# A change to a kernel

A Trainium2 kernel in raw Bass. Each change is traced through the code before it is run; then its result is given, and at the end why.

## The inputs

From the reference program:

~~~python
D_MODEL = 1024
BATCH = 1
SEQ = 512
DEPTH = 1
DEC_BATCH = 8
DEC_SEQ = 1
PAST_LEN = 2048
PAGE_SIZE = 128
HEAD_DIM = 64
N_HEADS = D_MODEL // HEAD_DIM
N_KV = 4
HPG = N_HEADS // N_KV
CMP_STRIDE = 16
CMP_BLOCK = 2 * CMP_STRIDE
CMP_HIDDEN = HEAD_DIM
SEL_BLOCK = 64
N_SELECT = 16
WINDOW = 512
Q_BLOCK = 128
S5_WIDTH = D_MODEL // 2
S5_CH = 16
S5_GROUPS = S5_WIDTH // S5_CH
S5_STATE = 64
D_FF = 4 * D_MODEL
D_Q = N_HEADS * HEAD_DIM
D_KV = N_KV * HEAD_DIM
D_IN = D_Q + 6 * D_KV + 3 * N_HEADS + S5_WIDTH + 2 * D_MODEL
SPLITS = [D_Q, D_Q + 6 * D_KV, D_Q + 6 * D_KV + 3 * N_HEADS, D_Q + 6 * D_KV + 3 * N_HEADS + S5_WIDTH]
EPS = 1e-6
NEG = -1e30
FORCE = 1e4
WIN_CACHE = min(WINDOW, PAST_LEN)
N_PAGES = PAST_LEN // PAGE_SIZE
N_PHYS = DEC_BATCH * N_PAGES + max(1, (DEC_BATCH * N_PAGES) // 4)
kernel_name = 'nsa_s5_gated_hybrid_step'
~~~

The reference program's inputs, by name, type and shape:

~~~text
x_prompt: float32 [1, 512, 1024]
x_sample: float32 [8, 1, 1024]
cache_kv_cmp: float32 [160, 128, 2, 4, 64]
cache_kv_slc: float32 [160, 128, 2, 4, 64]
state_kv_win: float32 [8, 512, 2, 4, 64]
state_s5: float32 [8, 32, 64, 2]
page_table: int32 [8, 16]
norm_mix_pre: float32 [1024]
norm_mix_post: float32 [1024]
norm_mlp_pre: float32 [1024]
norm_mlp_post: float32 [1024]
w_in: float32 [1024, 5168]
cmp_pe_k: float32 [32, 64]
cmp_w1_k: float32 [32, 64, 64]
cmp_w2_k: float32 [64, 64]
cmp_pe_v: float32 [32, 64]
cmp_w1_v: float32 [32, 64, 64]
cmp_w2_v: float32 [64, 64]
s5_a_re: float32 [32, 64]
s5_a_im: float32 [32, 64]
s5_log_dt: float32 [32]
s5_b_re: float32 [32, 64, 16]
s5_b_im: float32 [32, 64, 16]
s5_c_re: float32 [32, 16, 64]
s5_c_im: float32 [32, 16, 64]
s5_d: float32 [512]
s5_w_glu: float32 [512, 512]
s5_b_glu: float32 [512]
w_branch_nsa: float32 [1024, 1024]
w_branch_s5: float32 [512, 1024]
w_out: float32 [1024, 1024]
w_mlp_up: float32 [1024, 4096]
w_mlp_down: float32 [4096, 1024]
~~~

## The kernel

This version passes the check below. Parts that the changes do not touch are left out, as marked.

~~~python
from contextlib import ExitStack
import numpy as np
import concourse.bass as bass
from concourse import mybir
ALU = mybir.AluOpType
ACT = mybir.ActivationFunctionType
AX = mybir.AxisListType.X
F32 = mybir.dt.float32
BF16 = mybir.dt.bfloat16
I32 = mybir.dt.int32
P = 128
D = 1024
KD = D // P
T = 512
TT = T // P
NB = 8
NT = T + NB
HALF = NT // 2
PAGE = 128
N_PAGES = 16
N_PHYS = 160
NG, HPG, DH = 4, 4, 64
NH = NG * HPG
KVW = 2 * NG * DH
STRIDE = 16
NCH = N_PAGES * PAGE // STRIDE
NC = NCH - 1
NCP = T // STRIDE - 1
SELB = 64
NSEL = 33
TOPK = 16
WIN = 512
G5, N5, C5 = 32, 64, 16
NST = G5 // 2
FF = 4096
KF = FF // P
EPS = 1e-6
NEG = -1e30
FORCE = 1e4
C_KV = 1024
C_GN = C_KV + 3 * KVW
C_U = C_GN + 3 * NH
C_GM = C_U + 512
TWO_PI = 2.0 * np.pi
RND = 12582912.0
SLOT = 4096
NS = 3
CO_ID = 0
CO_MASK = CO_ID + P
CO_CMASK = CO_MASK + P
CO_ROWV = CO_CMASK + TT * NCP
CO_HSUM = CO_ROWV + TT
CO_HSUMT = CO_HSUM + 32
CO_BM = CO_HSUMT + P
CO_BMT = CO_BM + NB
CO_HM = CO_BMT + P
CO_ROW = CO_HM + NH
CO_GM16 = CO_ROW + 2
CO_N = CO_GM16 + 4 * NB
# ... lines 60 to 98 left out
PLAN = stream_plan()
SLAB = {(k, a): n for n, (k, a, _, _) in enumerate(PLAN)}
def landed_counts(who):
    counts, total = [], [0] * NS
    for n, entry in enumerate(PLAN):
        total[n % NS] += 16 * entry[2 + who]
        counts.append(total[n % NS])
    return counts
LANDED = [landed_counts(0), landed_counts(1)]
# ... lines 108 to 126 left out
HEAD_UNITS, REST_UNITS = projection_units()
N_UNITS_A = len(HEAD_UNITS) + len(REST_UNITS)
KV_TILES = [(c, m) for c in range(3) for m in range(4)]
def build(nc, a):
    with ExitStack() as ctx:
        def sb(name, shape, dt=F32):
            return ctx.enter_context(nc.sbuf_tensor(name, shape, dt))
        def sem(name):
            return ctx.enter_context(nc.semaphore(name))
# ... lines 136 to 142 left out
        hT = sb("hT", [P, KD, NT])
        QO = sb("QO", [P, 2 * KD * NT])
        KVU = sb("KVU", [P, 12 * NT])
        kvs = sb("kvs", [NB, 3 * KVW])
        R = sb("R", [P, 16896])
        stream = sb("stream", [P, NS, SLOT])
        small = sb("small", [P, 1600])
        qT = QO[:, 0:KD * NT].rearrange("p (k t) -> p k t", t=NT)
        oT = QO[:, KD * NT:].rearrange("p (k t) -> p k t", t=NT)
        kT = KVU[:, 0:4 * NT].rearrange("p (k t) -> p k t", t=NT)
        vtm = KVU[:, 4 * NT:4 * NT + 2048].rearrange("p (t c) -> p t c", t=TT)
        uT = KVU[:, 8 * NT:12 * NT].rearrange("p (k t) -> p k t", t=NT)
        ident = consts[:, CO_ID:CO_ID + P]
        used = [0]
        def tiny(n):
            used[0] += n
            assert used[0] <= 1600
            return small[:, used[0] - n:used[0]]
        gT = tiny(2 * KD).rearrange("p (w k) -> p w k", w=2)
        are, aim, ldt = tiny(NST), tiny(NST), tiny(NST)
        dt, mag, ang, ang2, sn, sh, cs = (tiny(NST) for _ in range(7))
        abr, abi, nabi, den, cor, coi, s5t, s5u = (tiny(NST) for _ in range(8))
        ur, ui, tp0, tp1 = (tiny(NST) for _ in range(4))
        ssq, rstd = tiny(5), tiny(5)
        epsb = tiny(1)
        s5d, bglu = tiny(4), tiny(4)
        h0T = tiny(2 * NST * NB).rearrange("p (i r b) -> p i r b", i=NST, r=2)
        buS = tiny(2 * NST * NB).rearrange("p (i r b) -> p i r b", i=NST, r=2)
        hS = tiny(2 * NST * 9).rearrange("p (i r b) -> p i r b", i=NST, r=2)
        sst = tiny(4 * NB).rearrange("p (k b) -> p k b", k=4)
        gtm = tiny(TT * 3 * NH).rearrange("p (t c) -> p t c", t=TT)
        gs8 = tiny(3 * NH)
        gsTs = tiny(NB)
        pos = tiny(1)
        gd = tiny(3)
        dmx, dsm, dinv = tiny(3), tiny(3), tiny(3)
        amx, asm, ainv = tiny(8), tiny(8), tiny(8)
        cmx, csm = tiny(NH), tiny(NH)
        PS = ctx.enter_context(nc.psum_tensor("PS", [P, 8, 512], F32))
        consts_in = sem("consts_in")
# ... lines 183 to 187 left out
        par_in = sem("par_in")
        slab_in = [sem(f"slab_in{i}") for i in range(NS)]
        rows_in = [sem(f"rows_in{i}") for i in range(NS)]
        slab_used = sem("slab_used")
        act_ch = sem("act_ch")
        dve_ch = sem("dve_ch")
        pool_ch = sem("pool_ch")
        masks_ready = sem("masks_ready")
        zero_ready = sem("zero_ready")
        root_ready = sem("root_ready")
        xn_ready = sem("xn_ready")
        xnt_full = sem("xnt_full")
        xnt_free = sem("xnt_free")
        pair_full = sem("pair_full")
        pair_free = sem("pair_free")
        ldt_ready = sem("ldt_ready")
        ang_ready = sem("ang_ready")
        trig_ready = sem("trig_ready")
        unit_ready = sem("unit_ready")
# ... lines 207 to 264 left out
        gain_in = sem("gain_in")
        x2_in = sem("x2_in")
        x1_ready = sem("x1_ready")
# ... lines 268 to 274 left out
        BBT = R[:, 0:4096].rearrange("p (r i c) -> p r i c", r=2, i=NST)
        CCT = R[:, 4096:8192].rearrange("p (r i c) -> p r i c", r=2, i=NST)
        BBP = R[:, 8192:12288].rearrange("p (r i c) -> p r i c", r=2, i=NST)
        CCP = R[:, 12288:16384].rearrange("p (r i c) -> p r i c", r=2, i=NST)
        TAB = R[:, 8192:16384].rearrange("p (s r i t) -> p s r i t", s=2, r=2, i=4)
        WK = R[:, 16384:16896]
        STO = R[0:9, 8192:12288].rearrange("p (i c r) -> p i c r", i=NST, r=2)
# ... lines 282 to 291 left out
        XT = R[:, 0:1536].rearrange("p (s c) -> p s c", s=3)
        w1c = R[:, 1536:3584].rearrange("p (k s h) -> p k s h", k=2, s=8)
        SH = R[:, 3584:4096]
        PRE = R[:, 4096:4608]
        GEL = R[:, 4608:5120]
# ... lines 297 to 300 left out
        ROWSP = R[:, 9824:9824 + 6144].rearrange("p (w g s d) -> p w g s d", w=3, g=4, s=8)
        QP = R[:, 9824:11872].rearrange("p (q b c) -> p q b c", q=2, b=NB)
        SA = R[:, 11872:13921]
        SW = R[:, 13921:14434]
        SC = R[:, 14434:14563]
        IMP = R[0:32, 14564:14697]
        SSEL = R[0:32, 14700:14733]
        SELX = R[:, 14740:14773]
        GH = R[:, 14780:14828]
        CMPA = R[0:32, 14828:15917].rearrange("p (j i) -> p j i", j=NSEL)
        CMPB = R[0:32, 1536:2625].rearrange("p (j i) -> p j i", j=NSEL)
        TIE = R[0:32, 2625:3714].rearrange("p (j i) -> p j i", j=NSEL)
        PTA = R[:, 1536:4096].rearrange("p (g c) -> p g c", c=P)
        PTN = R[0:NB, 4096:4352].rearrange("p (r c) -> p r c", r=2)
        PTC = R[:, 4352:4480]
        PNB = R[:, 4480:4496].rearrange("p (r b) -> p r b", r=2)
        OD = R[0:NH, 9824:11872].rearrange("p (x d) -> p x d", d=DH)
        OE = R[0:NH, 11872:13920].rearrange("p (x d) -> p x d", d=DH)
        OS = R[0:NH, 16160:16672].rearrange("p (b d) -> p b d", d=DH)
        KCZ = R[:, 16672:16796].rearrange("p (q j n) -> p q j n", q=2, j=2)
        KZ = R[:, 0:4096].rearrange("p (j k t) -> p j k t", j=2, k=4)
        PP = R[:, 9824:11872].rearrange("p (s r c) -> p s r c", s=2, r=2)
        PTP = R[:, 11872:13920].rearrange("p (s k c) -> p s k c", s=2, k=2)
        PTPC = R[:, 5216:5728].rearrange("p (s c) -> p s c", s=2)
        PCP = R[:, 14176:14176 + TT * NH * NCP].rearrange("p (t h n) -> p t h n", t=TT, h=NH)
        zT = R[:, 0:4 * NT].rearrange("p (k t) -> p k t", t=NT)
        sgl = R[:, 4 * NT:6 * NT].rearrange("p (s t) -> p s t", s=2)
        mxb = R[:, 6 * NT:14 * NT].rearrange("p (s k t) -> p s k t", s=2, k=4)
        mT = R[:, 14 * NT:22 * NT].rearrange("p (k t) -> p k t", t=NT)
        zo = R[:, 22 * NT:24 * NT].rearrange("p (s t) -> p s t", s=2)
        ytm = KVU[:, 0:5 * D].rearrange("p (t d) -> p t d", d=D)
        x1 = QO[:, 0:5 * D].rearrange("p (t d) -> p t d", d=D)
        xn2 = QO[:, 5 * D:7 * D].rearrange("p (s d) -> p s d", s=2)
        gain = QO[:, 7 * D:8 * D]
        fT = R[:, 0:KF * NT].rearrange("p (k t) -> p k t", t=NT)
        def slab(n):
            return stream[:, n % NS, :]
        def slab_page(kind, arg, x):
            if kind == "kpage":
                return (4 * arg[1] + x // 4) * N_PAGES + 4 * arg[0] + x % 4
            return arg[0] * N_PAGES + x
        def wait_slab(eng, n):
            if PLAN[n][2]:
                eng.wait_ge(slab_in[n % NS], LANDED[0][n])
            if PLAN[n][3]:
                eng.wait_ge(rows_in[n % NS], LANDED[1][n])
        def pair(u):
            return PS[:, 2 * (u % 2):2 * (u % 2) + 2, :]
        def halves(ap):
            return ap.rearrange("p (h t) -> p h t", h=2)
        UA = N_UNITS_A
        U_GLU = UA
        U_MIX = U_GLU + 4
        U_OUT = U_MIX + 4 * KD
        U_UP = U_OUT + 2 * KD
        U_DOWN = U_UP + KF
        RS = [(b, half, kind, s4) for b in range(NB + 1) for half in range(2) for kind in range(2) for s4 in range(4)]
        KR = [(q, b, p) for q in range(5) for b in range(NB) for p in range(2)]
        N_RS = len(RS)
        TASKS = [(t, p, h, j, 2 if t < 2 else 1) for t in range(TT) for p in range(2)
                 for h in range(0, HPG, 2 if t < 2 else 1) for j in range(2)]
        NTK = len(TASKS)
        def softmaxes(n):
            if TASKS[n][4] == 1:
                return [(r, 0, r, r, 0) for r in range(2)]
            return [(2 * x + r, x, r, x, 256 * r) for x in range(2) for r in range(2)]
        def scale_probs(eng, n, i, x, r, bank, c0):
            t, p, h, j, nx = TASKS[n]
            col = 3 * ((2 * p + j) * HPG + h + x) + 1 + r
            k = 4 * (n % 2) + i
            S = PP[:, n % 2, bank, c0:c0 + P * (t + 1)]
            return eng.tensor_scalar(S, S, ainv[:, k:k + 1], gtm[:, t, col:col + 1], ALU.mult, ALU.mult)
        def blocks(n, ap, w):
            if TASKS[n][4] == 1:
                return ap[:, 0:w].unsqueeze(1)
            return ap.rearrange("p (r c) -> p r c", r=2)[:, :, 0:w]
        OUT_ORDER = [("g", 0)]
# ... lines 378 to 382 left out
        def _(sp):
            sp.dma_start(consts[:, :], a["consts"]).then_inc(consts_in, 16)
            def par(dst, src):
                sp.dma_start(dst, src, allow_slow_non_contiguous=True).then_inc(par_in, 16)
            for t in range(TT):
                sp.dma_start(xtm[:, t, :], a["x_prompt"][0, P * t:P * t + P, :]).then_inc(x_in[t], 16)
# ... lines 389 to 392 left out
            def small_loads():
# ... lines 394 to 408 left out
                for g in range(N_PAGES):
                    sp.dma_start(pages8[8 * g:8 * g + 8, :], a["page_table"].rearrange("b (o n) -> n o b", o=1)[g]
                                  .to_broadcast([8, NB]), allow_slow_non_contiguous=True).then_inc(pages_in, 16)
            wq = a["w_in"].rearrange("(k p) c -> p k c", p=P)
            slc = a["cache_kv_slc"].rearrange("n t k g d -> n t (k g d)")
            for n, (kind, arg, count, _) in enumerate(PLAN):
# ... lines 415 to 418 left out
                S = slab(n)
# ... lines 420 to 426 left out
                elif kind == "q":
                    dst = S.rearrange("p (k h j d) -> p k h j d", k=KD, h=HPG, j=2)
                    for j in range(2):
                        for h in range(HPG):
                            c0 = ((2 * arg[0] + j) * HPG + h) * DH
                            sp.dma_start(dst[:, :, h, j, :], wq[:, :, c0:c0 + DH]).then_inc(done, 16)
                elif kind == "cmp":
                    for s_ in kv_store:
                        sp.wait_ge(s_, 16 * len(KV_TILES) // 4)
                    sp.dma_start(S[0:NCP + 1, :], a["kv_cmp_prompt"].rearrange(
                        "o (n f s) k g d -> f (o n) (s k g d)", f=2, s=8)[arg[1]]).then_inc(done, 16)
                elif kind == "winrows":
                    kv, bh = arg
                    dst = S.rearrange("p (b g c) -> p b g c", b=4, g=4)
                    for b4 in range(4):
                        src = a["state_kv_win"][4 * bh + b4].rearrange("(g t) k x d -> t k g (x d)", t=P)[:, kv]
                        sp.dma_start(dst[:, b4], src).then_inc(done, 16)
                elif kind in ("kpage", "vpage"):
                    sp.wait_ge(pages_in, 16 * (1 + N_PAGES))
# ... lines 446 to 455 left out
                elif kind == "mix":
                    c0 = arg[0] * P
                    dst = S[:, 0:3 * D].rearrange("p (w k c) -> p w k c", w=3, c=P)
                    for w in range(2):
                        sp.dma_start(dst[:, w], wq[:, :, C_GM + w * D + c0:C_GM + w * D + c0 + P]).then_inc(done, 16)
                    wn = a["w_branch_nsa"].rearrange("(q j h d) c -> q j d h c", q=2, j=2, h=HPG)
                    for q in range(2):
# ... lines 463 to 480 left out
        ROWS = [P] * TT + [NB]
        N_PAR = 12
        NORM_UNITS = [(t, half) for t in range(5) for half in range(2)]
        @block.gpsimd
        def _(pool):
            n_ch = [0]
            def link(ins):
                n_ch[0] += 1
                ins.then_inc(pool_ch, 1)
                pool.wait_ge(pool_ch, n_ch[0])
# ... lines 491 to 493 left out
            for grp in range(4):
                if grp < 2:
                    pool.wait_ge(pair_free, HEAD_UNITS.index(("bb", 1, 3) if grp == 0 else ("cc", 1, 3)) + 1)
                if grp >= 2:
                    pool.wait_ge(h_ready, 4 * (grp - 1))
# ... lines 499 to 532 left out
            for n, (kind, arg, _, count) in enumerate(PLAN):
# ... lines 534 to 543 left out
                for x in range(1, 16, 2):
                    at = slab_page(kind, arg, x)
                    pool.indirect_dma_start(dst[:, x, :], None, slc_rows, bass.IndirectOffsetOnAxis(
                        ap=row_kv[:, kv, at:at + 1], axis=0)).then_inc(rows_in[n % NS], 16)
            pool.wait_ge(od_full, 1)
# ... lines 549 to 555 left out
                ins.then_inc(as_p, 1)
            pool.wait_ge(copies, 16 * 4)
        @block.scalar
        def _(act):
            n_ch = [0]
            def link(ins):
                n_ch[0] += 1
                ins.then_inc(act_ch, 1)
                act.wait_ge(act_ch, n_ch[0])
            def rms(src, junk_, ready):
                for t, r in enumerate(ROWS):
                    ready(t)
                    link(nc.scalar.activation(junk_[0:r, :], src[0:r, t, :], ACT.Square,
                                              accum_out=ssq[0:r, t:t + 1]))
                nc.scalar.activation(ssq[:, 0:TT], ssq[:, 0:TT], ACT.Sqrt, scale=1.0 / D,
                                     bias=epsb[:, :])
                nc.scalar.activation(ssq[0:NB, TT:5], ssq[0:NB, TT:5], ACT.Sqrt, scale=1.0 / D,
                                     bias=epsb[0:NB, :]).then_inc(root_ready, 1)
            act.wait_ge(masks_ready, 1)
            rms(xtm, junk, lambda t: act.wait_ge(x_in[t], 16))
            act.wait_ge(par_in, 16 * N_PAR)
            nc.scalar.activation(dt, ldt, ACT.Exp).then_inc(ldt_ready, 1)
            act.wait_ge(ang_ready, 1)
            nc.scalar.activation(mag, mag, ACT.Exp)
            nc.scalar.activation(sn, ang2, ACT.Sin)
            nc.scalar.activation(sh, ang2, ACT.Sin, scale=0.5).then_inc(trig_ready, 1)
            act.wait_ge(zero_ready, 2)
            for r, name in enumerate(("s5_c_re", "s5_c_im")):
                for ii in range(4):
                    for g in range(2):
# ... lines 586 to 589 left out
            nkv = 0
            for u, unit in enumerate(HEAD_UNITS + REST_UNITS):
                act.wait_ge(pair_full, u + 1)
                kind = unit[0]
                pr = pair(u)
                if kind == "gemm" and unit[4][0] != "gn":
# ... lines 596 to 599 left out
                    elif to[0] == "q":
                        dst = qT[:, to[1], :]
                        scale = DH ** -0.5
                        if to[1] == 0:
                            for s_ in kv_store:
                                act.wait_ge(s_, 16 * len(KV_TILES) // 4)
                    elif to[1] > 0 and to[2] < 2:
                        dst = kT[:, 2 * (to[1] - 1) + to[2], :]
# ... lines 608 to 614 left out
                elif kind == "tr":
# ... lines 616 to 623 left out
                    nc.scalar.activation(dst, pr[:, 0, :].rearrange("p (t c) -> p t c", t=TT),
                                         ACT.Copy).then_inc(pair_free, 1)
                    act.wait_ge(pair_free, u + 1)
                    name = ("kv_cmp_prompt", "kv_slc_prompt", "kv_win_prompt")[c]
                    out = a[name].rearrange("o (t p) k g d -> p (o t) (k g d)", p=P)[:, :, P * m:P * m + P]
                    act.dma_start(out, dst).then_inc(kv_store[nkv % 4], 16)
                    nkv += 1
                    continue
# ... lines 632 to 640 left out
                else:
                    ins = nc.scalar.activation(h0T if kind == "h0" else buS,
                                               pr[:, 0, 0:256].rearrange("p (i r b) -> p i r b", i=NST, r=2), ACT.Copy)
                ins.then_inc(pair_free, 1)
            act.wait_ge(y_free, 4)
            for k, kv in enumerate("kv"):
# ... lines 647 to 672 left out
            def xt_evac(r, w):
                act.wait_ge(xt_full, r + 1)
                if r >= 3:
                    act.wait_ge(xt_used, r - 2)
                bank = 4 + r % 3 if r < N_RS else 6 + (r - N_RS) % 2
                nc.scalar.activation(XT[:, r % 3, 0:w], PS[:, bank, 0:w], ACT.Copy).then_inc(xt_ready, 1)
            def gelu(b):
                w = 4 * (NC if b < NB else NCP)
                act.wait_ge(pre_ready, b + 1)
                if b:
                    act.wait_ge(l2_full, b)
                nc.scalar.activation(GEL[:, 0:w], PRE[:, 0:w], ACT.Gelu_apprx_tanh).then_inc(gelu_ready, 1)
# ... lines 685 to 691 left out
            for r in range(len(KR)):
                xt_evac(N_RS + r, 512)
                if r == 15:
                    act.wait_ge(sc_max, 1)
                    nc.scalar.activation(SC[:, 0:NC], SC[:, 0:NC], ACT.Exp, bias=dmx[:, 0:1],
                                         accum_out=dsm[:, 0:1]).then_inc(sc_exp, 1)
            act.wait_ge(smax, 1)
            nc.scalar.activation(SA, SA, ACT.Exp, bias=dmx[:, 1:2], accum_out=dsm[:, 1:2])
            nc.scalar.activation(SW[:, 1:513], SW[:, 1:513], ACT.Exp, bias=dmx[:, 2:3],
                                 accum_out=dsm[:, 2:3]).then_inc(sexp, 1)
            for v in range(6):
                act.wait_ge(pt_full, v + 1)
# ... lines 704 to 719 left out
            for n in range(NTK + 1):
# ... lines 721 to 731 left out
                if n >= 1:
# ... lines 733 to 737 left out
                    nc.scalar.activation(blocks(m, PTP[:, m % 2, 0, :], P * (t + 1)),
                                         blocks(m, PS[:, 5, :], P * (t + 1)), ACT.Copy).then_inc(at_a, 1)
            act.wait_ge(ao_free, NTK)
            for q in range(4):
                ins = nc.scalar.activation(zT[:, q, :], uT[:, q, :], ACT.Gelu_apprx_tanh)
            ins.then_inc(z_ready, 1)
            for m in range(4):
                u = U_GLU + m
                act.wait_ge(pair_full, u + 1)
                if m >= 2:
                    act.wait_ge(os5_ready, m - 1)
                nc.scalar.activation(halves(sgl[:, m % 2, :]), pair(u)[:, :, 0:HALF], ACT.Sigmoid,
                                     bias=bglu[:, m:m + 1]).then_inc(pair_free, 1)
            for m in range(KD):
                for w in range(4):
                    u = U_MIX + 4 * m + w
                    act.wait_ge(pair_full, u + 1)
                    if m >= 2 and w == 0:
                        act.wait_ge(mix_ready, m - 1)
                    nc.scalar.activation(halves(mxb[:, m % 2, w, :]), pair(u)[:, :, 0:HALF],
                                         ACT.Sigmoid if w < 2 else ACT.Copy).then_inc(pair_free, 1)
            act.dma_start(x1[:, 0:TT, :], a["x_prompt"].rearrange("o (t p) d -> p (o t) d", p=P)).then_inc(x2_in, 16)
            act.dma_start(x1[0:NB, TT, :], a["x_sample"].rearrange("b o d -> (b o) d")).then_inc(x2_in, 16)
            act.dma_start(gain, a["norm_mix_post"].rearrange("(o d) -> o d", o=1).to_broadcast([P, D])
                          ).then_inc(gain_in, 16)
            def out_units(base, stage):
                for i, (kind, m) in enumerate(OUT_ORDER):
                    u = base + i
                    act.wait_ge(pair_full, u + 1)
                    pr = pair(u)
                    if kind == "g":
                        ins = nc.scalar.activation(halves(stage[:, m % 2, :]), pr[:, :, 0:HALF], ACT.Copy)
                    else:
                        nc.scalar.activation(ytm[0:NB, TT, P * m:P * m + P], pr[0:NB, 1, 0:P], ACT.Copy)
                        ins = nc.scalar.activation(ytm[:, 0:TT, P * m:P * m + P],
                                                   pr[:, 0, :].rearrange("p (t c) -> p t c", t=TT), ACT.Copy)
                    ins.then_inc(pair_free, 1)
                act.wait_ge(pair_free, base + len(OUT_ORDER))
            out_units(U_OUT, zo)
            rms(ytm, xn2[:, 0, :], lambda t: None)
            rms(x1, xn2[:, 0, :], lambda t: act.wait_ge(x1_ready, t + 1))
            act.dma_start(gain, a["norm_mlp_post"].rearrange("(o d) -> o d", o=1).to_broadcast([P, D])
                          ).then_inc(gain_in, 16)
            for m in range(KF):
                u = U_UP + m
                act.wait_ge(pair_full, u + 1)
                nc.scalar.activation(halves(fT[:, m, :]), pair(u)[:, :, 0:HALF], ACT.Relu).then_inc(pair_free, 1)
            out_units(U_DOWN, hT)
            rms(ytm, xn2[:, 0, :], lambda t: None)
            for t in range(5):
                act.wait_ge(x1_ready, 6 + t)
                if t < TT:
                    act.dma_start(a["y_prompt"][0, P * t:P * t + P, :], x1[:, t, :]).then_inc(stores, 16)
                else:
                    act.dma_start(a["y_sample"].rearrange("b o d -> (b o) d"), x1[0:NB, TT, :]).then_inc(stores, 16)
            act.wait_ge(stores, 16 * 8)
        @block.vector
        def _(dve):
            n_ch = [0]
            def link(ins):
                n_ch[0] += 1
                ins.then_inc(dve_ch, 1)
                dve.wait_ge(dve_ch, n_ch[0])
            V = nc.vector
            V.memset(epsb, EPS)
            dve.wait_ge(consts_in, 16)
            V.tensor_copy(idb[:, :], ident)
            V.tensor_copy(maskb[:, :], consts[:, CO_MASK:CO_MASK + P]).then_inc(masks_ready, 1)
            def pre_norm(first, src, dst, gains, which):
                dve.wait_ge(root_ready, which + 1)
                link(V.reciprocal(rstd[:, 0:TT], ssq[:, 0:TT]))
                link(V.reciprocal(rstd[0:NB, TT:5], ssq[0:NB, TT:5]))
                def evac(t):
                    for half in range(2):
                        v = first + 2 * t + half
                        w = ROWS[t]
                        dve.wait_ge(xnt_full, v + 1)
                        V.tensor_tensor(hT[:, 4 * half:4 * half + 4, P * t:P * t + w],
                                        PS[:, 4 + v % 4, 0:4 * w].rearrange("p (k c) -> p k c", k=4),
                                        gains[:, 4 * half:4 * half + 4].unsqueeze(2).to_broadcast([P, 4, w]),
                                        ALU.mult).then_inc(xnt_free, 1)
                for t, r in enumerate(ROWS):
                    if t >= 2:
                        dve.wait_ge(xnt_full, first + 2 * (t - 1))
                    V.tensor_scalar(dst[0:r, t % 2, :], src[0:r, t, :], rstd[0:r, t:t + 1], None,
                                    ALU.mult).then_inc(xn_ready, 1)
                    if t:
                        evac(t - 1)
                evac(4)
            dve.wait_ge(g_in, 32)
            pre_norm(0, xtm, xn, gT[:, 0, :], 0)
            dve.wait_ge(par_in, 16 * N_PAR)
            dve.wait_ge(pages_in, 16 * (1 + N_PAGES))
            link(V.tensor_scalar(row_kv[:, 0], pages[:, :], 2.0 * PAGE, consts[:, CO_ROW:CO_ROW + 1], ALU.mult, ALU.add))
            V.tensor_scalar(row_kv[:, 1], row_kv[:, 0], 1.0, None, ALU.add)
            link(V.tensor_scalar(row_cmp[:, 0], pages8[:, :], 16.0, consts[:, CO_ROW + 1:CO_ROW + 2],
                                 ALU.mult, ALU.add))
            V.tensor_scalar(row_cmp[:, 1], row_cmp[:, 0], 1.0, None, ALU.add).then_inc(rows_ready, 1)
            dve.wait_ge(ldt_ready, 1)
            V.tensor_tensor(mag, are, dt, ALU.mult)
# ... lines 838 to 847 left out
            link(V.tensor_tensor(abi, mag, sn, ALU.mult))
            V.tensor_scalar(nabi, abi, -1.0, None, ALU.mult).then_inc(unit_ready, 1)
            link(V.tensor_tensor(den, are, are, ALU.mult))
            link(V.tensor_tensor(s5t, aim, aim, ALU.mult))
# ... lines 852 to 862 left out
            CR, CI = (x.unsqueeze(2).to_broadcast([P, NST, C5]) for x in (cor, coi))
# ... lines 864 to 875 left out
            def y_evac(q):
                dve.wait_ge(y_full, q + 1)
                V.scalar_tensor_tensor(uT[:, q, 0:T], uT[:, q, 0:T], s5d[:, q:q + 1], PS[:, 6, 0:T],
                                       ALU.mult, ALU.add)
                V.scalar_tensor_tensor(uT[:, q, T:NT], uT[:, q, T:NT], s5d[:, q:q + 1], PS[:, 7, 0:NB],
                                       ALU.mult, ALU.add).then_inc(y_free, 1)
            t1, t2, xr, xi = (w[:, 0:T] for w in W5[0:4])
            for i in range(NST):
                if i % 4 == 0:
                    dve.wait_ge(table_ready, i // 4 + 1)
                if i == 0:
                    dve.wait_ge(pair_free, 22)
                ct, st = TAB[:, (i // 4) % 2, 0, i % 4, :], TAB[:, (i // 4) % 2, 1, i % 4, :]
                hr, hi = W5[4 + 2 * (i % 2)], W5[5 + 2 * (i % 2)]
# ... lines 890 to 920 left out
            def permute(w):
                b, half, kind = w // 4, w // 2 % 2, w % 2
                n = NCH if b < NB else NCP + 1
                s = SLAB[("cmp", (b, half))]
                if kind == 0:
                    wait_slab(dve, s)
                if w >= 3:
                    dve.wait_ge(xt_full, 4 * (w - 2))
                V.tensor_copy(ROWSP[0:n, w % 3], slab(s)[0:n].rearrange("p (s k g d) -> p k g s d", s=8, k=2, g=4)
                              [:, kind]).then_inc(perm_ready, 1)
# ... lines 931 to 987 left out
            V.tensor_reduce(gd, GH.rearrange("p (h r) -> p r h", r=3), AX, ALU.add)
            V.reduce_max(dmx[:, 0:1], SC[:, 0:NC], AX, negate=True).then_inc(sc_max, 1)
            dve.wait_ge(sc_exp, 1)
            link(V.reciprocal(dinv[:, 0:1], dsm[:, 0:1]))
            V.tensor_scalar(SC[:, 0:NC], SC[:, 0:NC], dinv[:, 0:1], None, ALU.mult).then_inc(pc_ready, 1)
            link(V.memset(IMP, 0.0))
            dve.wait_ge(imp_full, 1)
# ... lines 995 to 1006 left out
            link(V.tensor_reduce(SSEL, CMPA, AX, ALU.add))
            V.tensor_scalar(SSEL, SSEL, float(TOPK), None, ALU.is_lt).then_inc(sel_ready, 1)
            dve.wait_ge(selx_full, 1)
            link(V.tensor_scalar(SELX, PS[:, 5, 0:NSEL], 1.0, -NEG, ALU.subtract, ALU.mult))
# ... lines 1011 to 1019 left out
            V.reduce_max(dmx[:, 2:3], SW[:, 1:513], AX, negate=True)
            V.reduce_max(dmx[:, 1:2], SA, AX, negate=True).then_inc(smax, 1)
            dve.wait_ge(sexp, 1)
            link(V.reciprocal(dinv[:, 1:3], dsm[:, 1:3]))
# ... lines 1024 to 1037 left out
            link(V.tensor_tensor(OD, OD, OE, ALU.add))
            V.tensor_reduce(OS, OD.rearrange("p (b g) d -> p b d g", g=NG), AX, ALU.add).then_inc(ot_ready, 1)
            for t in range(TT):
                dve.wait_ge(cs_full, t + 1)
# ... lines 1042 to 1064 left out
            for n in range(NTK + 2):
                if n < NTK:
# ... lines 1067 to 1069 left out
                    S = PS[:, bank:bank + 2, :]
                    if nx == 2:
                        S = S.rearrange("p x (r c) -> p (x r) c", r=2)
                    V.reduce_max(amx[:, k:k + 2 * nx], S[:, :, 0:P * (t + 1)], AX, negate=True).then_inc(as_max, 1)
                if 1 <= n <= NTK:
                    m = n - 1
# ... lines 1076 to 1088 left out
                if n < NTK:
                    dve.wait_ge(as_exp, n + 1)
                    k, nx = 4 * (n % 2), TASKS[n][4]
                    V.reciprocal(ainv[:, k:k + 2 * nx], asm[:, k:k + 2 * nx]).then_inc(as_rec, 1)
                    dve.wait_ge(as_rec, n + 1)
                    for i, x, r, bank, c0 in softmaxes(n):
# ... lines 1095 to 1097 left out
            for m in range(4):
                dve.wait_ge(pair_free, U_GLU + m + 1)
                V.tensor_tensor(uT[:, m, :], zT[:, m, :], sgl[:, m % 2, :], ALU.mult).then_inc(os5_ready, 1)
            for m in range(KD):
                dve.wait_ge(pair_free, U_MIX + 4 * m + 4)
                A, B, N_, S_ = (mxb[:, m % 2, w, :] for w in range(4))
                V.tensor_tensor(A, A, N_, ALU.mult)
                link(V.tensor_tensor(B, B, S_, ALU.mult))
                V.tensor_tensor(mT[:, m, :], A, B, ALU.add).then_inc(mix_ready, 1)
            def post_norm(which, roots):
                dve.wait_ge(root_ready, roots + 1)
                dve.wait_ge(gain_in, 16 * (which + 1))
                V.reciprocal(rstd[:, 0:TT], ssq[:, 0:TT])
                link(V.reciprocal(rstd[0:NB, TT:5], ssq[0:NB, TT:5]))
                for t, r in enumerate(ROWS):
                    link(V.scalar_tensor_tensor(ytm[0:r, t, :], ytm[0:r, t, :], rstd[0:r, t:t + 1], gain[0:r, :],
                                                ALU.mult, ALU.mult))
                    V.tensor_tensor(x1[0:r, t, :], x1[0:r, t, :], ytm[0:r, t, :], ALU.add).then_inc(x1_ready, 1)
            dve.wait_ge(x2_in, 32)
            post_norm(0, 1)
            pre_norm(10, x1, xn2, gT[:, 1, :], 2)
            for m in range(KF):
                dve.wait_ge(pair_free, U_UP + m + 1)
                V.tensor_tensor(fT[:, m, :], fT[:, m, :], fT[:, m, :], ALU.mult).then_inc(f_ready, 1)
            post_norm(1, 3)
        @block.tensor
        def _(pe):
            M = nc.tensor.matmul
            def tp(out, in_, rows=P):
                return nc.tensor.transpose(out, in_, ident[0:rows, 0:rows])
            def norm_transposes(first, src):
                for v0, (t, half) in enumerate(NORM_UNITS):
                    v = first + v0
                    r = ROWS[t]
                    pe.wait_ge(xn_ready, first // 2 + t + 1)
                    if v >= 4:
                        pe.wait_ge(xnt_free, v - 3)
                    for k in range(4):
                        ins = tp(PS[:, 4 + v % 4, r * k:r * k + r],
                                 src[0:r, t % 2, P * (4 * half + k):P * (4 * half + k) + P], r)
                    ins.then_inc(xnt_full, 1)
            def open_pair(u):
                if u >= 2:
                    pe.wait_ge(pair_free, u - 1)
            def gemm(u, lhs, rhs, w=P):
                n = len(lhs)
                for hf in range(2):
                    for k in range(n):
                        ins = M(pair(u)[0:w, hf, 0:HALF], lhs[k], rhs[k][:, HALF * hf:HALF * hf + HALF],
                                start=(k == 0), stop=(k == n - 1))
                return ins
            def back(u, src, w=P):
                for t in range(TT):
                    tp(pair(u)[:, 0, w * t:w * t + w], src[0:w, P * t:P * t + P], w)
                return tp(pair(u)[0:NB, 1, 0:w], src[0:w, T:NT], w)
# ... lines 1153 to 1159 left out
            def projection(u, unit):
# ... lines 1161 to 1163 left out
                if kind == "gemm":
# ... lines 1165 to 1168 left out
                    S = slab(n)[:, 0:KD * width].rearrange("p (k c) -> p k c", c=width)
                    ins = gemm(u, [S[:, k, P * m:P * m + w] for k in range(KD)], [hT[:, k, :] for k in range(KD)], w)
                    ins.then_inc(pair_full, 1)
                    if last_of[n] == u:
                        pe.wait_ge(pair_full, u + 1)
                        pe.sem_inc(slab_used, 1)
                    return
# ... lines 1176 to 1198 left out
                else:
                    pe.wait_ge(pair_free, u - 1)
                    for i in range(NST):
                        for r in range(2):
                            ins = M(pr[:, 0, 16 * i + 8 * r:16 * i + 8 * r + 8], BBT[:, r, i, :],
                                    uT[:, i // 4, T:NT], start=True, stop=True)
                ins.then_inc(pair_full, 1)
            def s5_slot(i):
                if i < NST:
# ... lines 1208 to 1226 left out
            for u, unit in enumerate(HEAD_UNITS):
                projection(u, unit)
            pe.wait_ge(pair_free, len(HEAD_UNITS))
            slot = 0
            for i, unit in enumerate(REST_UNITS):
# ... lines 1232 to 1235 left out
            while slot <= NST:
                s5_slot(slot)
                slot += 1
            pe.wait_ge(pair_free, UA)
            for v in range(8):
                if v >= 2:
# ... lines 1242 to 1268 left out
            def layer1(r):
                b, half, kind, s4 = RS[r]
                n = 4 * (NCH if b < NB else NCP + 1)
                pe.wait_ge(xt_ready, r + 1)
                if b >= 2 and r % 16 == 0:
                    pe.wait_ge(l2_ready, b - 1)
                ins = M(PS[:, 2 * (b % 2) + kind, 0:n], w1c[:, kind, 4 * half + s4, :], XT[:, r % 3, 0:n],
                        start=(half == 0 and s4 == 0), stop=(half == 1 and s4 == 3))
                ins.then_inc(xt_used, 1)
                if r % 16 == 15:
                    pe.wait_ge(xt_used, r + 1)
                    pe.sem_inc(acc_full, 1)
            def layer2(b):
                n = NC if b < NB else NCP
                pe.wait_ge(gelu_ready, b + 1)
                M(PS[0:64, 2 * (b % 2), 0:4 * n], w2[0:64, :], GEL[0:64, 0:4 * n], start=True, stop=True)
                for g in range(4):
                    ins = M(PS[0:n, 2 * (b % 2) + 1, 64 * g:64 * g + 64], GEL[64:128, n * g:n * g + n], w2[64:128, :],
                            start=True, stop=True)
                ins.then_inc(l2_full, 1)
# ... lines 1289 to 1299 left out
            BP = [(b, p) for b in range(NB) for p in range(2)]
# ... lines 1301 to 1307 left out
            def key_t(r):
# ... lines 1309 to 1312 left out
                S = slab(n).rearrange("p (b g c) -> p b g c", b=4, g=4)
# ... lines 1314 to 1320 left out
            def key_s(r):
                q, b, p = KR[r]
                pe.wait_ge(xt_ready, N_RS + r + 1)
                if r == 64:
                    pe.wait_ge(sc_max, 1)
                ins = M(PS[:, q, :], QP[:, p, b, :], XT[:, (N_RS + r) % 3, :],
                        start=(b == 0 and p == 0), stop=(b == NB - 1 and p == 1))
                ins.then_inc(xt_used, 1)
                if r % 16 == 15:
                    pe.wait_ge(xt_used, N_RS + r + 1)
                    pe.sem_inc(s_full, 1)
# ... lines 1332 to 1358 left out
            def out_bank(r, b):
                return PS[0:NH, 4 * r + b // 2, 256 * (b % 2):256 * (b % 2) + 256]
            def new_token(r, b):
                c0 = KVW * (1 + r) + 256
                M(out_bank(r, b), PTN[:, r, NH * b:NH * b + NH], kvs[:, c0:c0 + 256], start=True, stop=False)
            for b in range(NB):
# ... lines 1365 to 1367 left out
                S = slab(n).rearrange("p (b g c) -> p b g c", b=4, g=4)
# ... lines 1369 to 1374 left out
            for b in range(NB):
# ... lines 1376 to 1379 left out
                S = slab(n).rearrange("p (x c) -> p x c", x=16)
# ... lines 1381 to 1399 left out
            def scores(n):
                t, p, h, j, nx = TASKS[n]
                if n >= 2:
                    pe.wait_ge(as_exp, n - 1)
                for i, x, r, bank, c0 in softmaxes(n):
                    S = PS[:, 1 + 2 * (n % 2) + bank, c0:c0 + P * (t + 1)]
                    M(S, qT[:, 4 * p + h + x, P * t:P * t + P], KZ[:, j, 2 * r + p, 0:P * (t + 1)],
                      start=True, stop=False)
                    ins = M(S[:, P * t:P * t + P], idb[:, :], maskb[:, :], start=False, stop=True)
                ins.then_inc(as_full, 1)
# ... lines 1410 to 1455 left out
            S = slab(n)[:, 0:2048].rearrange("p (k c) -> p k c", k=4)
            for m in range(4):
                open_pair(U_GLU + m)
                ins = gemm(U_GLU + m, [S[:, k, P * m:P * m + P] for k in range(4)], [zT[:, k, :] for k in range(4)])
                ins.then_inc(pair_full, 1)
            pe.wait_ge(pair_full, U_GLU + 4)
            pe.sem_inc(slab_used, 1)
            for m in range(KD):
                n = SLAB[("mix", (m,))]
                wait_slab(pe, n)
                S = slab(n)[:, 0:3 * D].rearrange("p (w k c) -> p w k c", w=3, c=P)
                S5 = slab(n)[:, 3 * D:3 * D + 512].rearrange("p (k c) -> p k c", c=P)
                for w in range(4):
# ... lines 1469 to 1474 left out
                    ins = gemm(u, [(S[:, w, k, :] if w < 3 else S5[:, k, :]) for k in range(nk)],
                               [src[:, k, :] for k in range(nk)])
                    ins.then_inc(pair_full, 1)
                pe.wait_ge(pair_full, U_MIX + 4 * m + 4)
                pe.sem_inc(slab_used, 1)
            def out_units(base, key, kt, per, src, stage):
                for i, (kind, m) in enumerate(OUT_ORDER):
                    u = base + i
                    open_pair(u)
                    if kind == "g":
                        n = SLAB[(key, (m // per,))]
                        wait_slab(pe, n)
                        S = slab(n).rearrange("p (k c) -> p k c", k=kt)
                        c = P * (m % per)
                        ins = gemm(u, [S[:, k, c:c + P] for k in range(kt)], [src[:, k, :] for k in range(kt)])
                        ins.then_inc(pair_full, 1)
                        if m % per == per - 1:
                            pe.wait_ge(pair_full, u + 1)
                            pe.sem_inc(slab_used, 1)
                    else:
                        back(u, stage[:, m % 2, :]).then_inc(pair_full, 1)
            pe.wait_ge(mix_ready, KD)
            out_units(U_OUT, "out", KD, 4, mT, zo)
            norm_transposes(10, xn2)
            pe.wait_ge(xnt_free, 20)
            for m in range(KF):
# ... lines 1501 to 1504 left out
                S = slab(n).rearrange("p (k c) -> p k c", k=KD)
                c = P * (m % 4)
                ins = gemm(u, [S[:, k, c:c + P] for k in range(KD)], [hT[:, k, :] for k in range(KD)])
                ins.then_inc(pair_full, 1)
                if m % 4 == 3:
                    pe.wait_ge(pair_full, u + 1)
                    pe.sem_inc(slab_used, 1)
            pe.wait_ge(f_ready, KF)
            out_units(U_DOWN, "down", KF, 1, fT, hT)
INPUTS = ["x_prompt", "x_sample", "cache_kv_cmp", "cache_kv_slc", "state_kv_win", "state_s5", "page_table",
# ... lines 1515 to 1518 left out
KVS = (2, NG, DH)
OUTPUTS = [("y_prompt", (1, T, D)), ("y_sample", (NB, 1, D)),
# ... lines 1521 to 1524 left out
def kernel(**inputs):
# ... lines 1526 to 1532 left out
    for name, v in given.items():
        arrays[f"in_{name}"] = v
        aps[name] = nc.dram_tensor(f"in_{name}", v.shape, mybir.dt.from_np(v.dtype), kind="ExternalInput").ap()
    for name, shape in OUTPUTS:
        aps[name] = nc.dram_tensor(f"out_{name}", shape, F32, kind="ExternalOutput").ap()
# ... lines 1538 to 1541 left out
~~~

## The check

Each version is built for the chip and then run in the instruction-level simulator with its race detector on. The run must end, and the outputs must be finite and agree with the reference within bounds. A version can fail by a data race, a semaphore race, a deadlock, NaN or inf, wrong values, a read of memory that it has not written, or a refusal by the build. The simulator fills memory that was never written with NaN and refuses most reads of bytes that still belong to an earlier tile. The race detector takes semaphore waits and drains, with what follows from them, as order. Queue order serves between TensorE's matmuls and transposes, except in the row-tile case below; on another engine it does not order a compute instruction's write after an earlier compute instruction's read, whatever the distance. It also counts as data races, when nothing orders them, two engines on one PSUM bank and 32-partition quadrant, reads included; two matmuls from different row tiles of one tiling mode into one bank and quadrant; and two Pool instructions in which different Q7 cores both read or both write the same 16 partitions, the cores being counted from each operand's start partition. A wait on an engine's compute instruction covers its earlier compute instructions. Most reads of SBUF or PSUM bytes last written under another tensor's name are refused, padding included.

## Change 1, to the kernel above

~~~diff
--- before.py
+++ after.py
@@ -165,6 +165,7 @@
         ur, ui, tp0, tp1 = (tiny(NST) for _ in range(4))
         ssq, rstd = tiny(5), tiny(5)
         epsb = tiny(1)
+        sqm = tiny(5 * KD).rearrange("p (t m) -> p t m", t=5)
         s5d, bglu = tiny(4), tiny(4)
         h0T = tiny(2 * NST * NB).rearrange("p (i r b) -> p i r b", i=NST, r=2)
         buS = tiny(2 * NST * NB).rearrange("p (i r b) -> p i r b", i=NST, r=2)
@@ -194,6 +195,8 @@
         pool_ch = sem("pool_ch")
         masks_ready = sem("masks_ready")
         zero_ready = sem("zero_ready")
+        yg_ready = sem("yg_ready")
+        ssq_ready = sem("ssq_ready")
         root_ready = sem("root_ready")
         xn_ready = sem("xn_ready")
         xnt_full = sem("xnt_full")
@@ -332,6 +335,7 @@
         x1 = QO[:, 0:5 * D].rearrange("p (t d) -> p t d", d=D)
         xn2 = QO[:, 5 * D:7 * D].rearrange("p (s d) -> p s d", s=2)
         gain = QO[:, 7 * D:8 * D]
+        sqj = KVU[:, 5 * D:5 * D + 5 * P].rearrange("p (t c) -> p t c", t=5)
         fT = R[:, 0:KF * NT].rearrange("p (k t) -> p k t", t=NT)
         def slab(n):
             return stream[:, n % NS, :]
@@ -562,15 +566,15 @@
                 n_ch[0] += 1
                 ins.then_inc(act_ch, 1)
                 act.wait_ge(act_ch, n_ch[0])
+            def root(c0, c1, rows):
+                return nc.scalar.activation(ssq[0:rows, c0:c1], ssq[0:rows, c0:c1], ACT.Sqrt, scale=1.0 / D,
+                                            bias=epsb[0:rows, :])
             def rms(src, junk_, ready):
                 for t, r in enumerate(ROWS):
                     ready(t)
                     link(nc.scalar.activation(junk_[0:r, :], src[0:r, t, :], ACT.Square,
                                               accum_out=ssq[0:r, t:t + 1]))
-                nc.scalar.activation(ssq[:, 0:TT], ssq[:, 0:TT], ACT.Sqrt, scale=1.0 / D,
-                                     bias=epsb[:, :])
-                nc.scalar.activation(ssq[0:NB, TT:5], ssq[0:NB, TT:5], ACT.Sqrt, scale=1.0 / D,
-                                     bias=epsb[0:NB, :]).then_inc(root_ready, 1)
+                    root(t, t + 1, r).then_inc(root_ready, 1)
             act.wait_ge(masks_ready, 1)
             rms(xtm, junk, lambda t: act.wait_ge(x_in[t], 16))
             act.wait_ge(par_in, 16 * N_PAR)
@@ -760,21 +764,27 @@
             act.dma_start(x1[0:NB, TT, :], a["x_sample"].rearrange("b o d -> (b o) d")).then_inc(x2_in, 16)
             act.dma_start(gain, a["norm_mix_post"].rearrange("(o d) -> o d", o=1).to_broadcast([P, D])
                           ).then_inc(gain_in, 16)
-            def out_units(base, stage):
+            def out_units(base, stage, which):
                 for i, (kind, m) in enumerate(OUT_ORDER):
                     u = base + i
-                    act.wait_ge(pair_full, u + 1)
+                    if kind == "g":
+                        act.wait_ge(pair_full, u + 1)
                     pr = pair(u)
                     if kind == "g":
                         ins = nc.scalar.activation(halves(stage[:, m % 2, :]), pr[:, :, 0:HALF], ACT.Copy)
                     else:
-                        nc.scalar.activation(ytm[0:NB, TT, P * m:P * m + P], pr[0:NB, 1, 0:P], ACT.Copy)
-                        ins = nc.scalar.activation(ytm[:, 0:TT, P * m:P * m + P],
-                                                   pr[:, 0, :].rearrange("p (t c) -> p t c", t=TT), ACT.Copy)
+                        act.wait_ge(yg_ready, KD * which + m + 1)
+                        act.wait_ge(pair_free, u)
+                        for t in range(TT):
+                            nc.scalar.activation(sqj[:, t, :], pr[:, 0, P * t:P * t + P], ACT.Square,
+                                                 accum_out=sqm[:, t, m:m + 1])
+                        ins = nc.scalar.activation(sqj[0:NB, TT, :], pr[0:NB, 1, 0:P], ACT.Square,
+                                                   accum_out=sqm[0:NB, TT, m:m + 1])
                     ins.then_inc(pair_free, 1)
-                act.wait_ge(pair_free, base + len(OUT_ORDER))
-            out_units(U_OUT, zo)
-            rms(ytm, xn2[:, 0, :], lambda t: None)
+                act.wait_ge(ssq_ready, which + 1)
+                root(0, TT, P)
+                root(TT, TT + 1, NB).then_inc(root_ready, 1)
+            out_units(U_OUT, zo, 0)
             rms(x1, xn2[:, 0, :], lambda t: act.wait_ge(x1_ready, t + 1))
             act.dma_start(gain, a["norm_mlp_post"].rearrange("(o d) -> o d", o=1).to_broadcast([P, D])
                           ).then_inc(gain_in, 16)
@@ -782,8 +792,7 @@
                 u = U_UP + m
                 act.wait_ge(pair_full, u + 1)
                 nc.scalar.activation(halves(fT[:, m, :]), pair(u)[:, :, 0:HALF], ACT.Relu).then_inc(pair_free, 1)
-            out_units(U_DOWN, hT)
-            rms(ytm, xn2[:, 0, :], lambda t: None)
+            out_units(U_DOWN, hT, 1)
             for t in range(5):
                 act.wait_ge(x1_ready, 6 + t)
                 if t < TT:
@@ -803,10 +812,7 @@
             dve.wait_ge(consts_in, 16)
             V.tensor_copy(idb[:, :], ident)
             V.tensor_copy(maskb[:, :], consts[:, CO_MASK:CO_MASK + P]).then_inc(masks_ready, 1)
-            def pre_norm(first, src, dst, gains, which):
-                dve.wait_ge(root_ready, which + 1)
-                link(V.reciprocal(rstd[:, 0:TT], ssq[:, 0:TT]))
-                link(V.reciprocal(rstd[0:NB, TT:5], ssq[0:NB, TT:5]))
+            def pre_norm(first, src, dst, gains, roots, make=None):
                 def evac(t):
                     for half in range(2):
                         v = first + 2 * t + half
@@ -816,7 +822,13 @@
                                         PS[:, 4 + v % 4, 0:4 * w].rearrange("p (k c) -> p k c", k=4),
                                         gains[:, 4 * half:4 * half + 4].unsqueeze(2).to_broadcast([P, 4, w]),
                                         ALU.mult).then_inc(xnt_free, 1)
+                if make:
+                    make(0)
                 for t, r in enumerate(ROWS):
+                    if make and t + 1 < len(ROWS):
+                        make(t + 1)
+                    dve.wait_ge(root_ready, roots + t + 1)
+                    link(V.reciprocal(rstd[0:r, t:t + 1], ssq[0:r, t:t + 1]))
                     if t >= 2:
                         dve.wait_ge(xnt_full, first + 2 * (t - 1))
                     V.tensor_scalar(dst[0:r, t % 2, :], src[0:r, t, :], rstd[0:r, t:t + 1], None,
@@ -1104,22 +1116,36 @@
                 V.tensor_tensor(A, A, N_, ALU.mult)
                 link(V.tensor_tensor(B, B, S_, ALU.mult))
                 V.tensor_tensor(mT[:, m, :], A, B, ALU.add).then_inc(mix_ready, 1)
-            def post_norm(which, roots):
+            def post_norm(which, base, roots):
+                dve.wait_ge(gain_in, 16 * (which + 1))
+                for i, (kind, m) in enumerate(OUT_ORDER):
+                    if kind == "t":
+                        dve.wait_ge(pair_full, base + i + 1)
+                        pr, c = pair(base + i), slice(P * m, P * m + P)
+                        V.tensor_tensor(ytm[0:NB, TT, c], pr[0:NB, 1, 0:P], gain[0:NB, c], ALU.mult)
+                        V.tensor_tensor(ytm[:, 0:TT, c], pr[:, 0, :].rearrange("p (t c) -> p t c", t=TT),
+                                        gain[:, c].unsqueeze(1).to_broadcast([P, TT, P]),
+                                        ALU.mult).then_inc(yg_ready, 1)
+                dve.wait_ge(pair_free, base + len(OUT_ORDER))
+                V.tensor_reduce(ssq[:, 0:TT], sqm[:, 0:TT, :], AX, ALU.add)
+                V.tensor_reduce(ssq[0:NB, TT:5], sqm[0:NB, TT:5, :], AX, ALU.add).then_inc(ssq_ready, 1)
                 dve.wait_ge(root_ready, roots + 1)
-                dve.wait_ge(gain_in, 16 * (which + 1))
                 V.reciprocal(rstd[:, 0:TT], ssq[:, 0:TT])
                 link(V.reciprocal(rstd[0:NB, TT:5], ssq[0:NB, TT:5]))
-                for t, r in enumerate(ROWS):
-                    link(V.scalar_tensor_tensor(ytm[0:r, t, :], ytm[0:r, t, :], rstd[0:r, t:t + 1], gain[0:r, :],
-                                                ALU.mult, ALU.mult))
-                    V.tensor_tensor(x1[0:r, t, :], x1[0:r, t, :], ytm[0:r, t, :], ALU.add).then_inc(x1_ready, 1)
+                def add(t):
+                    r = ROWS[t]
+                    V.scalar_tensor_tensor(x1[0:r, t, :], ytm[0:r, t, :], rstd[0:r, t:t + 1], x1[0:r, t, :],
+                                           ALU.mult, ALU.add).then_inc(x1_ready, 1)
+                return add
+            add = post_norm(0, U_OUT, 5)
             dve.wait_ge(x2_in, 32)
-            post_norm(0, 1)
-            pre_norm(10, x1, xn2, gT[:, 1, :], 2)
+            pre_norm(10, x1, xn2, gT[:, 1, :], 6, add)
             for m in range(KF):
                 dve.wait_ge(pair_free, U_UP + m + 1)
                 V.tensor_tensor(fT[:, m, :], fT[:, m, :], fT[:, m, :], ALU.mult).then_inc(f_ready, 1)
-            post_norm(1, 3)
+            add = post_norm(1, U_DOWN, 11)
+            for t in range(5):
+                add(t)
         @block.tensor
         def _(pe):
             M = nc.tensor.matmul
~~~

### Trace

Step 1. The hunks, in order.
- `sqm = tiny(5 * KD)` adds 40 columns to `small`.
- Two semaphores, `yg_ready` and `ssq_ready`, are added.
- `sqj` names KVU columns 5120 to 5759.
- `rms` now takes each root per tile, with one `root_ready` increment per tile. Its junk argument is unchanged.
- ACT `out_units` no longer copies to `ytm`. It squares the transposed PSUM into `sqj`, accumulates into `sqm`, then roots `ssq` once. Both `rms(ytm, ...)` calls go.
- DVE `pre_norm` waits for and inverts each tile's root separately, and may call `make(t + 1)` first.
- `post_norm` multiplies PSUM by `gain` into `ytm`, reduces `sqm` into `ssq`, and returns `add(t)`. The callers pass 5, 6 and 11 as root bases.

Step 2. Does `small` still fit? The tiny calls sum as follows: 16, 48, 112, 128, 64 give 368; `ssq` and `rstd` 378; `epsb` 379; `s5d` and `bglu` 387; `h0T` 643; `buS` 899; `hS` 1187; `sst` 1219; `gtm` 1411; `gs8` 1459; `gsTs` 1467; `pos` and `gd` 1471; the three 3-wide ones 1480; the 8-wide ones 1504; `cmx`, `csm` 1536. Adding 40 gives 1576, and the assert allows 1600. `sqj` ends at 5760 of KVU's 12 * 520 = 6240. Both fit.

Step 3. Do the root counts agree? The first `rms` gives 1 to 5, and `pre_norm(0, ..., 0)` waits for t + 1, thus 1 to 5. `out_units(U_OUT, zo, 0)` gives 6, and `post_norm(0, U_OUT, 5)` waits for 6. `rms(x1, ...)` gives 7 to 11, and `pre_norm(10, ..., 6, add)` waits for 7 to 11. The last `out_units` gives 12, and `post_norm(1, U_DOWN, 11)` waits for 12. All agree.

Step 4. Can the new PSUM reads by two engines meet? For a "t" unit, DVE waits `pair_full` at base + i + 1 and reads both banks of `pair(u)`; its second multiply increments `yg_ready`. ACT waits `yg_ready` at KD * which + m + 1, so 1, 4 and 8 for m = 0, 3, 7 in the first pass and 9 to 16 in the second. A wait on the second multiply covers the first. ACT then reads and increments `pair_free`, which PE's `open_pair` needs before it rewrites that pair. The Trainium skill's PSUM page makes two engines in one bank and quadrant an error even for two reads, but here the chain PE, DVE, ACT, PE is closed by `yg_ready` and `pair_free`.

Step 5. Can `sqj` be overwritten unordered, and can the three engines block each other? Inside a unit the five squares go to five slots. Before the next "t" unit, `act.wait_ge(pair_free, u)` proves that the preceding unit's ACT work ended. For blocking, unit by unit and among the three engines: PE needs only frees from two units back, DVE needs only `pair_full`, and ACT needs `pair_full` or `yg_ready`. OUT_ORDER's tail is partly left out, but DVE and ACT walk the same list, so neither waits on a later entry of the other. No cycle shows.

Step 6. Is `ytm`, now written by DVE, free of earlier readers? It overlays `kT`, `vtm` and part of `uT`. DVE writes only after a `pair_full` of U_OUT, which follows PE's mix matmuls. Those follow `z_ready` and the GLU units. ACT's Gelu read of `uT` precedes `z_ready`. The order carries over.

Step 7. Are `sqm`, `ssq` and `rstd` ordered? DVE waits `pair_free` at base + 16 before reducing, so all eight columns of `sqm` for each tile have been written; rows above NB of tile 4 are not read. ACT's roots wait `ssq_ready`. `rstd` is linked through the second reciprocal. In `pre_norm` tile t, the new reciprocal overwrites `rstd[t]` after `add(t)` read it. That is ordered, since `add(t)` increments `x1_ready`, ACT waits for it in `rms`, and the root that DVE waits for comes after.

Step 8. What did the old block waits in `pre_norm` protect? The removed line is `dve.wait_ge(root_ready, which + 1)`, met only after all five squares. The call left standing on ACT is `rms(x1, xn2[:, 0, :], lambda t: act.wait_ge(x1_ready, t + 1))`: every square writes its elementwise result into `xn2[:, 0, :]`. DVE's destination is `dst[0:r, t % 2, :]` with `dst = xn2`, so tiles 0, 2 and 4 go to the same columns 5120 to 6143 of QO.

Run by hand:
- DVE issues `add(0)`, raising `x1_ready` to 6 − 5 = 1, then `add(1)`, raising it to 2.
- ACT square 0 writes `xn2[:, 0]`, is linked, and root 0 brings `root_ready` to 7.
- DVE waits for 7, inverts, and writes `xn2[:, 0]` with the normalised tile 0, raising `xn_ready`.
- ACT, after root 0, waits `x1_ready` at 2, already met, and square 1 writes `xn2[0:128, 0, :]`.

Does anything order square 1 against DVE's tile 0 write? ACT's only wait is `x1_ready` at 2, which comes from `add(1)`, ahead of the tile 0 write in DVE's stream. DVE's only ACT wait is root 0, which precedes square 1. Neither knows of the other. PE's transposes of tile 0 read the same bytes behind `xn_ready` and are equally unordered with square 1. The `link` on square 1 orders only ACT's own stream.

Step 9. Later tiles, briefly. Square 2 waits `add(2)`, which DVE issues at the start of trip 1, after issuing the tile 0 write; an issue on DVE is not a completion, but the wait on `add(2)` covers earlier DVE work. It still does not cover PE's read of slot 0. Square 3 against DVE's tile 2 write repeats the tile 1 case.

Step 10. The first norm has the same shape with `junk` and `xn`, whose definitions are left out, so nothing is claimed about aliasing there. `gain` is reloaded after `rms(x1)`, and its DVE readers ended before `yg_ready` reached 8, so that is closed. `dve.wait_ge(x2_in, 32)` still precedes the first `add`. The final stores wait `x1_ready` 6 to 10, which `add` supplies.

Step 11. The one fault found is ACT's scratch in `xn2[:, 0, :]` overlapping DVE's per-tile output and PE's reads of it. It exists on every schedule as a pair of unordered accesses, so the race detector should report it before any final value is compared. Wrong values in the MLP input would be the consequence if it went undetected. Deadlock, space and counts were closed above. The forecast is a data race in the second pre-norm.

Verdict before the run: it fails with a data race (chance of passing: 4 in 100).

### Result

The version failed with a data race.

~~~text
RaceCondition: Single-core race (core 0)
WRITE(QO) without proper synchronization with prior op WRITE(QO) which is Activation instruction #670, but this WRITE is only synchronized with Activation instructions through #669.
Prior Instruction I-5020 : ACT Activation wait:S[x1_ready]>=2 out=[dt.float32@QO_set+5120:[[8320, 128], [1, 1024]], dt.float32@small_set+369:[[1600, 128], [1, 1]]] in=[dt.float32@QO_set+1024:[[8320, 128], [1, 1024]], 0, 1, 0] func=ActivationFunctionType.Square  update:S[act_ch]++1
Current Instruction I-6853 : DVE TensorScalarPtr wait:S[dve_ch]>=221 out=[dt.float32@QO_set+5120:[[8320, 128], [1, 1024]]] in=[dt.float32@QO_set:[[8320, 128], [1, 1024]], dt.float32@small_set+373:[[1600, 128], [1, 1]]] op0=AluOpType.mult reverse0=False op1=AluOpType.bypass reverse1=False apply_transpose=False is_tensor_scalar_addr=False is_scalar_tensor_tensor=False is_tensor_tensor_scan=False negate_second_output=False  update:S[xn_ready]++1
~~~

## Trying a fix

Step 8 found this: Activation #670 (I-5020) is square 1 writing scratch to QO columns 5120 to 6143 after `x1_ready` 2, and DVE's I-6853 is the tile 0 write there, ordered only through root 0, #669. The scratch needs columns outside `xn2`.

~~~diff
--- before.py
+++ after.py
@@ -786,5 +786,5 @@
                 root(TT, TT + 1, NB).then_inc(root_ready, 1)
             out_units(U_OUT, zo, 0)
-            rms(x1, xn2[:, 0, :], lambda t: act.wait_ge(x1_ready, t + 1))
+            rms(x1, KVU[:, 5 * D:6 * D], lambda t: act.wait_ge(x1_ready, t + 1))
             act.dma_start(gain, a["norm_mlp_post"].rearrange("(o d) -> o d", o=1).to_broadcast([P, D])
                           ).then_inc(gain_in, 16)
~~~

KVU columns 5120 to 6143 lie above `ytm` and inside the 6240, so no space is added. They overlay `sqj` and old `uT`; `ssq_ready` proves the earlier squares ended, the mix matmuls ended before U_OUT, and `link` closes each new square. DVE and PE touch none of them during this norm, and no count changes. The remaining risk is a later fault hidden by this stop, or something in left-out lines. Chance of passing: 90 in 100.

The patched version passed the check.

The pass confirms that no race, wait or bound of the check is broken with the scratch at KVU columns 5120 to 6143; the patched version was not run on a chip. It cures the fault: the shared bytes are gone, no wait is added, and the per-tile roots and their overlap stay. Nothing of the change is given up. The other printed call of `rms` passes `junk`, and no printed line shows a slip there.

## Why change 1 failed

A scratch output is a write like any other: where it shares bytes with the consumer's destination, each scratch write has to be ordered either before the consumer's write or after the last read of what the consumer wrote. Before the change, `dve.wait_ge(root_ready, which + 1)` put all five squares before DVE's writes, since the one increment came after them. `root(t, t + 1, r).then_inc(root_ready, 1)` took it away.

A chip could be harmed too: the Trainium skill's architecture page calls unsynced concurrent access to the same memory a real hazard, and square 1 can overwrite the normalised tile 0 before PE transposes it (not run).

The trace in hindsight. Step 8 decided it: it asked what the removed wait had protected and paired the two writes that the detector then stopped on.

The offsets in `small` bear out step 2's running sum, which puts `ssq` at 368 and `rstd` at 373. The further overlaps, PE's transposes in step 8 and the later tiles in step 9, are not named by the message; the patched version has none of them, since its scratch left `xn2`.

Step 5 leaned on the left-out tail of `OUT_ORDER`, and step 10 left `junk` and `xn` open. The pass of the patched version settles both for the check.

To carry over. When one wait for a whole batch is split into a wait per tile, check the throwaway outputs as well: a scratch that shares bytes with the consumer's destination may have been ordered by that one wait alone, and then needs other bytes or an order of its own.
